# A change to a kernel

A Trainium2 kernel in Tile. Each change is traced through the code before it is run; then its result is given, and at the end why.

## The inputs

From the reference program:

~~~python
D_MODEL = 1024
BATCH = 1
SEQ = 256
DEPTH = 2
HEAD_DIM = 64
A_HEADS = 8
B_HEADS = 4
C_HEADS = 4
A_WIDTH = A_HEADS * HEAD_DIM
B_WIDTH = B_HEADS * HEAD_DIM
C_WIDTH = C_HEADS * HEAD_DIM
MIX_WIDTH = A_WIDTH + B_WIDTH + C_WIDTH
MOBA_BLOCK = 256
MOBA_TOPK = 3
MOBA_QCHUNK = 128
RET_CHUNK = 256
MLSTM_CHUNK = 128
PAD_MULT = 256
CONV_K = 4
RMS_EPS = 1e-6
HEAD_NORM_EPS = 1e-5
ROPE_BASE = 10000.0
SPLIT_SIZES = [A_WIDTH] * 4 + [B_WIDTH] * 4 + [C_WIDTH] * 5 + [C_HEADS, C_HEADS]
N_IN = sum(SPLIT_SIZES)
DEPTH_2 = 1
GRID_W = 64
D_MIX = D_MODEL
N_Q_HEADS = 8
N_KV_HEADS = 2
GQA_GROUP = N_Q_HEADS // N_KV_HEADS
ATTN_W = N_Q_HEADS * HEAD_DIM
KV_W = N_KV_HEADS * HEAD_DIM
LRU_W = D_MIX - ATTN_W
LRU_BLOCKS = 8
LRU_BW = LRU_W // LRU_BLOCKS
LRU_C = 8.0
CONV_W = 4
CONV_PAD_L = 2
ROPE_THETA = 10000.0
ROPE_HALF = HEAD_DIM // 2
Q_BLOCK = 128
N_EXPERTS = 32
TOP_K = 4
D_FF = D_MODEL
SWIGLU_ALPHA = 1.702
SWIGLU_LIMIT = 7.0
MOE_BLOCK = 256
NORM_EPS = 1e-5
def setup_inputs(seed=0):
    out = dict(first_inputs(seed))
    for name, value in second_inputs(seed + 1).items():
        if name != "x":
            out[name + "_2"] = value
    return out
def setup_inputs(seed=0):
    import zlib
    import numpy as np
    out = dict(_drawn_inputs(seed))
    spreads = {}
    factors = {'b_gate_2': 8.0, 'b_up_2': 24.172, 'b_down_2': 8.0}
    for name, (base, spread) in spreads.items():
        noise = np.random.default_rng([zlib.crc32(name.encode()), seed]).standard_normal(out[name].shape)
        drawn = base * np.exp(spread * noise) if base else spread * noise
        out[name] = __import__('jax').numpy.asarray(drawn.astype(out[name].dtype))
    for name, factor in factors.items():
        out[name] = (out[name] * factor).astype(out[name].dtype)
    return out
~~~

## The kernel

This version passes the check below. Parts that the changes do not touch are left out, as marked.

~~~python
from collections import deque
from contextlib import ExitStack
import numpy as np
import concourse.bass as bass
import concourse.tile as tile
from concourse import mybir
F32 = mybir.dt.float32
F32R = mybir.dt.float32r
I32 = mybir.dt.int32
AF = mybir.ActivationFunctionType
OP = mybir.AluOpType
AX = mybir.AxisListType
NEG = -1e30
CAP = 64
LOOK = 3
def _cols(v):
    return np.asarray(v).reshape(-1, 128).T
def _col_layout():
# ... lines 19 to 25 stand in the diff
    return at, off
COLS, NCOLS = _col_layout()
ROWS = {"final": (0, 1024), "final2": (1024, 1024), "gb0": (2048, 8), "gb1": (2056, 8), "qg": (2064, 64),
        "kg": (2128, 64), "br": (2192, 32)}
NROWS = 2224
CST = {}
def _constants():
    f = np.float32
    p = np.arange(128)
    parts = []
    def add(name, a):
        a = np.asarray(a, f).reshape(128, -1)
        CST[name] = (sum(b.shape[1] for b in parts), a.shape[1])
        parts.append(a)
    add("ident", np.eye(128))
    slopes = np.exp2(f(-8.0) * np.arange(1, 9, dtype=f) / f(8)).astype(f)
    def bias(q, k):
# ... lines 43 to 54 left out
    th = (f(1) / (f(10000.0) ** np.linspace(0, 1, 32, dtype=f))).astype(f)
# ... lines 56 to 63 left out
    add("slot", np.tile(np.arange(64), 2)[None, :] + np.zeros((128, 1)))
    add("owner", np.where(p[:, None] // 32 == p[None, :] // 32, p[:, None] % 32, -1))
    return np.ascontiguousarray(np.concatenate(parts, axis=1), dtype=f)
# ... lines 67 to 71 left out
def _prep(i):
# ... lines 73 to 101 left out
    def put(name, v, off=0):
        v = _cols(v)
        c[:, COLS[name][0] + off:COLS[name][0] + off + v.shape[1]] = v
    for l in range(2):
# ... lines 106 to 108 left out
        put(f"cw{l}", a["conv_w"][l])
        put(f"cb{l}", a["conv_b"][l])
    put("n1g", a["norm1_g_2"][0])
    put("final", a["final_norm_w"])
    put("cw2", a["conv_w_2"][0])
    put("cb2", a["conv_b_2"][0])
    put("ba", a["lru_ba_2"][0])
    put("bi", a["lru_bi_2"][0])
    put("lam", a["lru_lam_2"][0])
    put("og", a["attn_out_g_2"][0])
# ... lines 119 to 124 stand in the diff
    z["x"] = np.ascontiguousarray(a["x"].reshape(2, 128, 1024).transpose(1, 0, 2))
    z["const"] = CONST
    return {k: np.ascontiguousarray(v) for k, v in z.items()}
class _Chains:
    def __init__(self):
        self.now, self.chains = 0, []
    def add(self, *steps, after=None):
        if after is not None and after in self.chains:
            after[0].extend(steps)
            return after
        self.chains.append([deque(steps), self.now + steps[0][0]])
        return self.chains[-1]
# ... lines 137 to 142 left out
    def step(self, c):
# ... lines 144 to 148 left out
    def finish(self, c):
        while c in self.chains:
            self.step(c)
# ... lines 152 to 154 left out
def _build(tc, T, out):
    nc = tc.nc
    V, S, G, PE = nc.vector, nc.scalar, nc.gpsimd, nc.tensor
    ctx = ExitStack()
    keep = ctx.enter_context(tc.tile_pool(name="keep", bufs=1))
    small = ctx.enter_context(tc.tile_pool(name="small", bufs=2))
    big = ctx.enter_context(tc.tile_pool(name="big", bufs=1))
    def slot(i, dt=F32):
        return big.tile([128, 2048], dt, name=f"s{i}")
    order, seq = [], []
    def sections(prefix, secs, pairs):
        for n, _, c in secs:
# ... lines 167 to 169 left out
        at = {}
# ... lines 171 to 181 left out
    nsec = len(order)
    for e in range(32):
        order += [(n, (e, h), 512) for n in ("w_gate_2", "w_up_2", "w_down_2") for h in range(4)]
    free, loaded, nxt = deque(), {}, [0]
    def give(*slots):
        free.extend(slots)
        while free and nxt[0] < len(order):
            name, ix, n = order[nxt[0]]
# ... lines 190 to 202 left out
    for hf in range(2):
        nc.sync.dma_start(x[:, hf, :], T["x"][:, hf, :])
    nc.scalar.dma_start(cols, T["cols"])
    ident, before, slots, owner = (cst[:, o:o + 128] for o in range(0, 512, 128))
    give(0, 1, 2, 3)
    one = keep.tile([128, 256], F32, name="one")
    V.memset(one, 1.0)
    rbc = keep.tile([128, 256], F32, name="rbc")
    def col(name, j, n=1):
        return cols[:, COLS[name][0] + j:COLS[name][0] + j + n]
# ... lines 213 to 215 left out
    def load_row(d, name, q=None):
        o, n = ROWS[name]
        (q or nc.scalar).dma_start(d, T["rows"][0:1, o:o + n].to_broadcast([128, n]))
    def sm(name, *shape, dt=F32, bufs=None):
        return small.tile([128, *shape], dt, name=name, bufs=bufs or 2)
    def rsqrt(y, v, n, room=None):
        i, t = room or (sm("rs_i", 20, dt=I32)[:, :n], sm("rs_t", 20)[:, :n])
        V.tensor_scalar(i, v.bitcast(I32), 1, None, op0=OP.arith_shift_right)
        V.tensor_scalar(y.bitcast(I32), i, -1.0, float(0x5F3759DF), op0=OP.mult, op1=OP.add)
        for _ in range(3):
# ... lines 226 to 234 left out
        V.tensor_scalar(s, y, 2.0, None, op0=OP.add)
        V.reciprocal(s, s)
        V.tensor_tensor(s, s, y, op=OP.mult)
        V.tensor_tensor(s2, s, s, op=OP.mult)
# ... lines 239 to 241 left out
        V.scalar_tensor_tensor(p, p, 1.0, s, op0=OP.add, op1=OP.mult)
        V.tensor_scalar(p, p, 2.0, None, op0=OP.mult)
# ... lines 244 to 251 left out
    mid = p1.enter_context(tc.tile_pool(name="mid", bufs=2))
    def bank(tag, bufs=1):
        return ps.tile([128, 512], F32, name=tag, bufs=bufs)
# ... lines 255 to 260 left out
    def two(t):
        return t.rearrange("p (a b) -> p a b", a=2)
    def heads(t):
        return t.rearrange("p (h d) -> p h d", d=64)
    todo = _Chains()
    chunks, done, pos = deque(), {}, [0]
    def split_chunk():
# ... lines 268 to 280 left out
        (V if el == "V" else G).tensor_tensor(lo, w, h.bitcast(F32), op=OP.subtract)
        chunks.append((h, lo))
        done[i] = done.get(i, 0) + 1
        if done[i] == 2:
            release(i)
        pos[0] += 1
    def next_chunk():
# ... lines 288 to 297 stand in the diff
            h, lo = next_chunk()
            for k in range(2):
                kt = 2 * c + k
# ... lines 301 to 303 left out
                todo.turn()
        return t
    def sec_feat(a, s=None):
        t = [pj(s), pj(s)]
        for c in range(4):
            h, lo = next_chunk()
            for k in range(2):
# ... lines 311 to 314 left out
                    mm3(d, h[:, k, f], lo[:, k, f], a[0][:, kt, :], a[1][:, kt, :], kt == 0 and fb % 2 == 0, kt == 7)
                todo.turn()
        return [two(v) for v in t]
# ... lines 318 to 325 stand in the diff
        for i in range(2):
# ... lines 327 to 333 stand in the diff
        for kt in range(8):
            last[0] = PE.transpose(t[kt // 2][:, kt % 2, 128 * hf:128 * hf + 128], x[:, hf, 128 * kt:128 * kt + 128], ident)
        return t
    def x_stats(eps, junk, bc=True, on_act=False):
        ss, r, rh = sm("ss", 2), sm("rr", 2), sm("rh", 2)
        for hf in range(2):
            sum_sq(ss[:, hf:hf + 1], x[:, hf, :], junk[:, hf, :], hf or on_act)
        rstd(r, ss, 2, 1024, eps)
        V.tensor_scalar(rh, r, 0.5, None, op0=OP.mult)
# ... lines 343 to 345 left out
    def spread(r):
        def step():
            t = bank("tr")
# ... lines 349 to 355 stand in the diff
            if j == 2:
                todo.flush()
            for c in range(2):
                h, lo = next_chunk()
                for k in range(2):
                    for hf in range(2):
                        q = slice(128 * hf, 128 * hf + 128)
                        mm3(t[c][hf], yT[0][:, p + k, q], yT[1][:, p + k, q], h[:, k, :], lo[:, k, :], j + k == 0, False)
                    todo.turn()
        todo.flush()
        p, w = pairs[-1], [next_chunk(), next_chunk()]
        for hf in range(2):
# ... lines 368 to 372 left out
        for hf in range(2):
# ... lines 374 to 377 left out
        t = mid.tile([128, 512], F32, name="th")[:, :src.shape[-1]]
        S.activation(t, src, AF.Tanh, scale=0.5)
        V.scalar_tensor_tensor(dst, t, 1.0, src, op0=OP.add, op1=OP.mult)
    def gate2(dst, src, r):
        t = mid.tile([128, 512], F32, name="t2")[:, :src.shape[-1]]
        S.activation(t, src, AF.Copy, scale=r)
        silu2(dst, t)
    def head_norm(y, gate, dst):
        v, g = (u.rearrange("p a (h d) -> p (a h) d", d=64) for u in (y, gate))
        st = {}
        def centre():
            s1 = sm("hn1", 8)
            V.tensor_reduce(s1, v, axis=AX.X, op=OP.add)
            V.tensor_scalar(s1, s1, 1.0 / 64, None, op0=OP.mult)
            V.tensor_tensor(v, v, s1[:, :, None].to_broadcast([128, 8, 64]), op=OP.subtract)
            st["sq"] = mid.tile([128, 512], F32, name="t2")
            S.activation(st["sq"], y.rearrange("p a b -> p (a b)"), AF.Square)
        def scale():
            s2, r = sm("hn2", 8), sm("hn3", 8)
            V.tensor_reduce(s2, heads(st["sq"]), axis=AX.X, op=OP.add)
            rstd(r, s2, 8, 64, 1e-5)
            G.tensor_tensor(g, g, r[:, :, None].to_broadcast([128, 8, 64]), op=OP.mult)
        def gated():
            V.scalar_tensor_tensor(dst, y, 0.5, gate, op0=OP.mult, op1=OP.mult)
        return [(1, centre), (2, scale), (3, gated)]
    s21, s22, s23 = slot(21), slot(22), slot(23)
    decay, mask = s23[:, 0:1536].rearrange("p (h q) -> p h q", h=4), s23[:, 1536:1792]
# ... lines 405 to 419 left out
    def hybrid(l, xt):
        hT, yT = parts(8), parts(10)
        for kt in range(8):
# ... lines 423 to 425 left out
        ysrc = lambda kt, hf: y[:, hf, 128 * kt:128 * kt + 128]
        ygain = lambda kt: col(f"y{l}", kt - 4)
        four = lambda v: v.rearrange("p (a b) -> p a b", a=4)
        t13, t14, t15, t16, t17, t18 = (slot(i) for i in range(13, 19))
        cx, cz = four(t13[:, 0:1024]), four(t13[:, 1024:2048])
        rt, bT = two(t13[:, 0:1024]), four(t13[:, 1024:2048])
        cqk = four(t14[:, 0:1024])
# ... lines 433 to 436 left out
        co, bv, gB = two(t16[:, 0:512]), two(t16[:, 1024:1536]), two(t16[:, 1536:2048])
        wx, gC = t17[:, 0:1536].rearrange("p (h q) -> p h q", h=4), two(t17[:, 1536:2048])
        pp, hc = t18[:, 0:1536].rearrange("p (h q) -> p h q", h=4), two(t18[:, 1536:2048])
        hb = two(t14[:, 1024:1536])
        cv = s22[:, 1152:1672].rearrange("p (a h d) -> p a h d", a=2, h=4)
        st = {}
        def scores_T(pp, kT, qT, factor, w, k0):
            c0, n = (256, 128) if k0 else (0, 256)
            t = [sc(), sc()]
            for i in range(2):
                for b in range(2):
                    p = slice(64 * b, 64 * b + 64)
                    PE.matmul(t[b][:, n * i:n * i + n], kT[p, i, k0:k0 + 128], qT[p, i, k0:256], start=True, stop=True)
            for b in range(2):
                V.scalar_tensor_tensor(pp[:, b::2, c0:c0 + n], two(t[b][:, :2 * n]), factor, w[:, b::2, c0:c0 + n],
                                       op0=OP.mult, op1=OP.mult)
        def mix(pp, d, h, hf, v):
            PE.matmul(d, pp[:, h, 128 * hf:128 * hf + 128], v(0, h), start=True, stop=hf == 0)
            if hf:
# ... lines 456 to 462 stand in the diff
        def conv_act(i):
            silu2(t14[:, 512 * i:512 * i + 512], t13[:, 1024 + 512 * i:1536 + 512 * i])
        def gates1():
            f = st["gz"][:, :, 4:8]
            a, m = (sm(f"ga{k}", 2, 4) for k in range(2))
            V.scalar_tensor_tensor(a, f, -1.0, f, op0=OP.mult, op1=OP.max)
            S.activation(a, a, AF.Exp, scale=-1.0)
# ... lines 470 to 472 left out
        def gates2():
# ... lines 474 to 486 left out
        def gates3():
# ... lines 488 to 495 left out
        def gates4(i):
            t = two(sc())
            uc = st["uc"]
            for j in range(2):
                h = 2 * i + j
                PE.matmul(t[:, j, :], ident[0:4, h:h + 1].to_broadcast([4, 128]), st["sm"][:, 2, :], start=True, stop=True)
            for j in range(2):
                h = 2 * i + j
                V.scalar_tensor_tensor(wx[:, h, 0:256], t[:, j, :], uc[:, h:h + 1], mask, op0=OP.subtract, op1=OP.add)
                V.scalar_tensor_tensor(wx[:, h, 256:384], t[:, j, 128:256], uc[:, 4 + h:5 + h], mask[:, 0:128],
                                       op0=OP.subtract, op1=OP.add)
            S.activation(wx[:, 2 * i:2 * i + 2, :], wx[:, 2 * i:2 * i + 2, :], AF.Exp, scale=-1.0)
# ... lines 508 to 523 left out
        def b_mix():
# ... lines 525 to 573 left out
        for hf in range(2):
# ... lines 575 to 577 left out
        t = sec_feat(hT)
        rb = rbc[:, None, :].to_broadcast([128, 2, 256])
        for i in range(2):
            V.tensor_tensor(cx[:, 2 * i:2 * i + 2, :], t[i], rb, op=OP.mult)
        c_conv = todo.add(*[(1, lambda b=b: conv(b)) for b in range(2)], (1, lambda: conv_act(0)),
                          *[(1, lambda b=b: conv(b)) for b in range(2, 4)], (1, lambda: conv_act(1)))
        t = sec_tok(hT, 264)
        gz = sm("gz", 2, 8)
        st["gz"] = gz
# ... lines 587 to 596 stand in the diff
            s, o = heads(t[hf]), heads(rt[:, hf, :])
            cs = rcos[:, None, 64 * hf:64 * hf + 64].to_broadcast([128, 8, 64])
            sn = rsin[:, None, 64 * hf:64 * hf + 64]
            r1 = mid.tile([128, 512], F32, name="t2")
            V.scalar_tensor_tensor(o, s, r[:, hf:hf + 1], cs, op0=OP.mult, op1=OP.mult)
            for a, b in ((0, 32), (32, 0)):
# ... lines 603 to 611 stand in the diff
        for hf in range(2):
            S.activation(bv[:, hf, :], t[hf][:, 0:256], AF.Copy, scale=r[:, hf:hf + 1])
            gate2(gB[:, hf, :], t[hf][:, 256:512], r[:, hf:hf + 1])
# ... lines 615 to 621 stand in the diff
        t = sec_feat(hT)
        for i in range(2):
            V.tensor_tensor(ak[:, 2 * i:2 * i + 2, :], t[i], rb, op=OP.mult)
        todo.finish(c_b)
        todo.add((1, lambda: a_scores(0, 0)), (2, lambda: a_scores(0, 1)), (2, lambda: a_trans(0, 0, 0)), (1, lambda: a_scores(1, 0)),
                 (1, lambda: a_trans(0, 1, 0)), (2, lambda: a_scores(1, 1)), (1, lambda: a_trans(1, 0, 0)),
                 (1, lambda: a_trans(1, 0, 1)), (1, lambda: a_trans(1, 1, 0)), (1, lambda: a_trans(1, 1, 1)))
        t = sec_tok(hT)
        for hf in range(2):
# ... lines 631 to 633 left out
        for hf in range(2):
# ... lines 635 to 637 left out
    def mixer(xt):
        hT, yT = parts(8), parts(10)
        gain = sm("gain", 8, bufs=1)
        V.tensor_tensor(gain, col("n1g", 0, 8), col("final", 0, 8), op=OP.mult)
        for kt in range(8):
# ... lines 643 to 646 left out
        flat = lambda v: v.rearrange("p a b -> p (a b)")
        t13, t14, t15, t16, t17, t18, t21, t22, t23 = (slot(i) for i in (13, 14, 15, 16, 17, 18, 21, 22, 23))
        cx, xc = four(t13[:, 0:1024]), four(t13[:, 1024:2048])
# ... lines 650 to 653 left out
        hs = [four(t16[:, 1024:2048]), four(t18[:, 0:1024])]
# ... lines 655 to 663 left out
        lam, hb = sm("lam", 3, 8, bufs=1), sm("hb", 2, 8, bufs=1)
# ... lines 665 to 669 left out
        V.tensor_tensor(m4, m4, p, op=OP.add)
        V.tensor_scalar(m4, m4, 4.0, None, op0=OP.mult)
        V.tensor_scalar(lam[:, 2, :], m4, -1.0, None, op0=OP.mult)
        V.tensor_scalar(hb[:, 0, :], col("ba", 0, 8), 0.5, None, op0=OP.mult)
        V.tensor_scalar(hb[:, 1, :], col("bi", 0, 8), 0.5, None, op0=OP.mult)
# ... lines 675 to 685 left out
            V.tensor_scalar(xc[:, b, :], cx[:, b, :], w(2), col("cb2", b), op0=OP.mult, op1=OP.add)
# ... lines 687 to 698 left out
        def scan_in(d):
            a, i, tt, q = flat(la[d]), flat(li[d]), flat(lt[d]), flat(hs[d])
            V.scalar_tensor_tensor(i, i, 1.0, flat(xc), op0=OP.add, op1=OP.mult)
            G.tensor_tensor(q, a, a, op=OP.mult)
            V.scalar_tensor_tensor(tt, q, 1.0, tt, op0=OP.add, op1=OP.mult)
            S.activation(tt, tt, AF.Sqrt, scale=0.25)
            (V if d else G).tensor_tensor(i, i, tt, op=OP.mult)
        def scan(d):
            for b in range(4):
                o = slice(None, None, -1) if d else slice(None)
                V.tensor_tensor_scan(hs[d][:, b, o], la[d][:, b, o], li[d][:, b, o], 0.0, OP.mult, OP.add)
# ... lines 710 to 717 stand in the diff
                for j, h0, n in ((0, 0, 8), (1, 8, 2)):
                    h = slice(h0, h0 + n)
                    V.tensor_tensor(heads(s1[:, hf, :])[:, h, :], v[:, hf, h, :], ct[:, j, hf, :][:, None, :].to_broadcast([128, n, 64]),
# ... lines 721 to 723 left out
                    for b in range(2):
                        V.tensor_tensor(o4[:, :, :, b, :], v4[:, :, :, 1 - b, :], s4[:, None, :, b, :].to_broadcast([128, n, 2, 16]),
                                        op=OP.mult)
                V.tensor_tensor(qk[:, hf, :], s1[:, hf, :], o[:, hf, :], op=OP.add)
            rstd(flat(qn), flat(ss), 20, 64, 1e-6)
            for hf in range(2):
                k = v[:, hf, 8:10, :]
# ... lines 731 to 736 stand in the diff
                    PE.transpose(t[:, o:o + 128], qk[:, hf, 128 * b:128 * b + 128], ident)
            n = len(blocks)
            S.activation(aT[:, blocks[0]:blocks[0] + n, :], t[:, :256 * n].rearrange("p (a b) -> p a b", b=256), AF.Copy,
                         scale=0.125 if blocks[0] < 4 else 1.0)
        def scores(hf, g):
            pr = mid.tile([128, 4, 256], F32, name="apr")
            mx, su = sm("amx", 4), sm("asum", 4, bufs=4)
            st["pr", hf, g], st["sum", hf, g] = pr, su
            for b in range(2):
# ... lines 746 to 751 left out
                for i in range(2):
                    j = 2 * i + b
                    S.activation(pr[:, j, :], t[:, 256 * i:256 * i + 256], AF.Exp, bias=mx[:, j:j + 1],
                                 scale=qn[:, hf, 4 * g + j:4 * g + j + 1], accum_out=su[:, j:j + 1])
# ... lines 756 to 778 left out
        def out_norm(c):
            ss, q = sm("oss", 2), sm(f"orr{c}", 2, bufs=1)
# ... lines 781 to 785 left out
        ysrc = lambda kt, hf: y[:, hf, 128 * kt:128 * kt + 128]
        og = lambda kt: col("og", kt)
# ... lines 788 to 801 left out
        def s_lg():
            t = sec_tok(hT, s="a")
            for hf in range(2):
                g = gl[:, hf, :]
                u, z = (mid.tile([128, 512], F32, name=n) for n in ("t2", "th"))
                S.activation(z, t[hf], AF.Copy, scale=r[:, hf:hf + 1])
                S.activation(u, z, AF.Square)
                V.tensor_scalar(u, u, 0.044715, 1.0, op0=OP.mult, op1=OP.add)
                G.tensor_tensor(u, z, u, op=OP.mult)
                S.activation(u, u, AF.Tanh, scale=0.7978845608028654)
                V.scalar_tensor_tensor(g, u, 1.0, z, op0=OP.add, op1=OP.mult)
# ... lines 813 to 819 stand in the diff
        s_q()
        s_kv()
        s_lx()
# ... lines 823 to 825 left out
        for hf, order in ((0, ((0, 0), (0, 1), (1, 0), (1, 1))), (1, ((0, 0), (1, 0), (1, 1), (0, 1)))):
# ... lines 827 to 843 left out
        scan_in(1)
        scan(1)
        lru_add()
# ... lines 847 to 853 stand in the diff
        for c in (PAIRS2[0] // 4, PAIRS2[2] // 4):
            t = [[pj(), pj()] for _ in range(2)]
            for p in (4 * c, 4 * c + 2):
# ... lines 857 to 869 left out
    def two_norms():
        u, fg, junk = two(slot(12)), slot(23)[:, 0:1024], slot(23)[:, 1024:2048]
        load_row(fg, "final")
        ss, v, q = (sm(n, 4, bufs=1) for n in ("ss4", "v4", "r4"))
        for hf in range(2):
# ... lines 875 to 881 left out
        for hf in range(2):
# ... lines 883 to 885 left out
    def busy(ins, n, t):
        with tc.issue_after(ins.ins) if ins else ExitStack():
            for _ in range(n):
                PE.matmul(t[:, 0:128], one[:, 0:128], one[:, 0:128], start=True, stop=True)
    for l in range(2):
        if not l:
            busy(None, 6, bank("pjb", 2))
        t = x_T(0)
        x_T(1, t)
        if not l:
            busy(last[0], 8, bank("pjb", 2))
        hybrid(l, t)
    t = x_T(0)
    x_T(1, t)
    mixer(t)
    p1.close()
    ps = ctx.enter_context(tc.tile_pool(name="pm", bufs=1, space=bass.MemoryType.PSUM))
    ew = ctx.enter_context(tc.tile_pool(name="ew", bufs=1))
# ... lines 904 to 909 stand in the diff
        t = ew.tile([128, 1024], dt, name="yw")
        return t[:, 0:512], t[:, 512:1024]
    raw = ew.tile([128, 1024], F32, name="yw")[:, 0:512]
    def split_bias():
        S.activation(bias[:, 0], raw, AF.Copy)
        V.tensor_tensor(bias[:, 1], raw, bias[:, 0].bitcast(F32), op=OP.subtract)
    G1, U1, M1, M2 = (bank(n) for n in ("g", "u", "m1", "m2"))
    for t in (G1, U1):
        V.memset(t[:, 256:512], 0.0)
    for t in (M1, M2):
        V.memset(t, 0.0)
    eps = ew.tile([128, 1], F32, name="eps")
    V.memset(eps, 1e-5)
    nc.scalar.dma_start(rbc, T["b_down"])
    def router():
        xT = t23.rearrange("p (k t) -> p k t", k=8)
        wr, br = t22[:, 1024:1280], t22[:, 1280:1312]
        lg, mr = (t22[:, o:o + 72].rearrange("p (a b) -> p a b", a=2) for o in (1312, 1384))
        mask, m8, sel, nv = (t22[:, o:o + n].rearrange("p (a b) -> p a b", a=2)
                             for o, n in ((1456, 64), (1520, 16), (1536, 16), (1552, 4)))
        nc.scalar.dma_start(wr, T["w_router"])
        load_row(br, "br")
        nc.scalar.dma_start(raw, T["bias"])
        r, _ = x_stats(1e-5, xh, False, True)
        tt = [bank(n) for n in ("a00", "a01", "a10", "a11")]
        x_T(0, [two(t) for t in tt])
        x_T(1, [two(t) for t in tt])
        for kt in range(8):
            t = two(tt[kt // 2])[:, kt % 2, :]
            if kt % 2:
                V.tensor_scalar(xT[:, kt, :], t, col("n2g", kt), None, op0=OP.mult)
            else:
                S.activation(xT[:, kt, :], t, AF.Copy, scale=col("n2g", kt))
        for hf in range(2):
            V.tensor_scalar(xh[:, hf, :], x[:, hf, :], r[:, hf:hf + 1], None, op0=OP.mult)
        t = G1
        for hf in range(2):
            for kt in range(8):
                ins = PE.matmul(t[:, 32 * hf:32 * hf + 32], xT[:, kt, 128 * hf:128 * hf + 128], wr.rearrange("p (k e) -> p k e", k=8)[:, kt, :],
# ... lines 949 to 953 left out
        for hf in range(2):
# ... lines 955 to 958 left out
            V.tensor_tensor(mask[:, hf, :], mr[:, hf, 0:32], lg[:, hf, 0:32], op=OP.not_equal)
            V.tensor_scalar(nv[:, hf, 0:1], m8[:, hf, 0:1], -1.0, None, op0=OP.mult)
            S.activation(gates[:, hf, :], lg[:, hf, 0:32], AF.Exp, bias=nv[:, hf, 0:1])
            V.scalar_tensor_tensor(gates[:, hf, :], gates[:, hf, :], 1.0, mask[:, hf, :], op0=OP.mult, op1=OP.mult,
                                   accum_out=nv[:, hf, 1:2])
            V.reciprocal(nv[:, hf, 1:2], nv[:, hf, 1:2])
            V.tensor_scalar(gates[:, hf, :], gates[:, hf, :], nv[:, hf, 1:2], None, op0=OP.mult)
        t = U1
        PE.matmul(t[:, 0:32], before, mask[:, 0, :], start=True, stop=True)
# ... lines 968 to 983 stand in the diff
        hi = ew.tile([128, 2, 64], F32R, name="hj")[:, :, 0:32]
        V.memset(d[:, 0:2, 32:64], 0.0)
        V.tensor_copy(d[:, 0:2, 0:32], rank)
        V.tensor_copy(hi, gates)
        V.tensor_copy(d[:, 2:4, 0:32], hi.bitcast(F32))
        V.tensor_tensor(d[:, 2:4, 32:64], gates, hi.bitcast(F32), op=OP.subtract)
        for k in range(4):
            PE.transpose(t[0:64, 128 * k:128 * k + 128], d[:, k, :], ident)
        V.tensor_copy(rg, t[0:64, :])
        for k in (0, 32):
            V.tensor_copy(sel[k:k + 32, :], ident[k:k + 32, k:k + 32])
    total = [[bank(f"a{hf}{c}") for c in range(2)] for hf in range(2)]
    def last_bias(h):
        if not h:
            gx = ew.tile([128, 256], F32, name="backm").rearrange("p (a q) -> p a q", a=2)
            V.tensor_copy(gx.rearrange("p a (q e) -> p a q e", q=4), gates[:, :, None, :].to_broadcast([128, 2, 4, 32]))
            for hf in range(2):
                PE.transpose(M1[:, 128 * hf:128 * hf + 128], gx[:, hf, :], ident)
            V.tensor_copy(one, M1[:, 0:256])
        for q in (h, h + 2):
            p = slice(32 * q, 32 * q + 32)
# ... lines 1005 to 1052 stand in the diff
        v = V.scalar_tensor_tensor(h, th, 1.0, h, op0=OP.add, op1=OP.mult)
        V.tensor_scalar(th, tt[1], 7.0, -7.0, op0=OP.min, op1=OP.max)
        V.scalar_tensor_tensor(h, th, 1.0, h, op0=OP.add, op1=OP.mult)
        if label:
# ... lines 1057 to 1077 stand in the diff
        return v, a
    def scatter(back, yp, stop=False):
        for hf in range(2):
            for k in range(2):
                for c in range(2):
                    p = slice(64 * c, 64 * c + 64)
                    last[0] = PE.matmul(total[hf][c], back[p, 128 * hf:128 * hf + 128], yp[k][p, :], start=False, stop=stop and k == 1,
                              skip_group_check=True)
# ... lines 1086 to 1120 stand in the diff
        V.tensor_scalar(own, owner, float(e), None, op0=OP.is_equal)
        return own
    own = new_own(0)
# ... lines 1124 to 1175 stand in the diff
        for c in range(2):
            d, o = x[:, hf, 512 * c:512 * c + 512], ss[:, 2 * hf + c:2 * hf + c + 1]
            V.tensor_tensor(d, d, total[hf][c], op=OP.add)
            S.activation(junk, d, AF.Square, accum_out=o)
    for hf in range(2):
        r, i, q = (a[:, hf:hf + 1] for a in (rr, ri, rt))
        for c in range(2):
            V.scalar_tensor_tensor(v[:, hf:hf + 1], ss[:, 2 * hf + c:2 * hf + c + 1], 1.0 / 1024, v[:, hf:hf + 1] if c else eps,
                                   op0=OP.mult, op1=OP.add)
        rsqrt(r, v[:, hf:hf + 1], 1, (i.bitcast(I32), q))
# ... lines 1186 to 1202 left out
~~~

## The check

Each version is built for the chip and then run in the instruction-level simulator with its race detector on. The run must end, and the outputs must be finite and agree with the reference within bounds. A version can fail by a data race, a semaphore race, a deadlock, NaN or inf, wrong values, a read of memory that it has not written, or a refusal by the build. The simulator fills memory that was never written with NaN and refuses most reads of bytes that still belong to an earlier tile. Tile gives a tile its slot at its first write; tiles of one tag take their slots in the order in which the code first writes them, while other ready work may be reordered; a deadlock over slots is found when the kernel is built.

## Change 1, to the kernel above

~~~diff
--- before.py
+++ after.py
@@ -19,7 +19,7 @@
     at, off = {}, 0
     for name, n in (
         ("norm0", 8), ("norm1", 8), ("y0", 4), ("y1", 4), ("cw0", 16), ("cw1", 16), ("cb0", 4), ("cb1", 4),
-        ("slotp", 1), ("n1g", 8), ("final", 8), ("cw2", 16), ("cb2", 4), ("ba", 8), ("bi", 8), ("lam", 8), ("og", 8), ("n2g", 8),
+        ("slotp", 1), ("upper", 1), ("n1g", 8), ("final", 8), ("cw2", 16), ("cb2", 4), ("ba", 8), ("bi", 8), ("lam", 8), ("og", 8), ("n2g", 8),
     ):
         at[name] = (off, n)
         off += n
@@ -119,6 +119,7 @@
     put("og", a["lru_out_g_2"][0], 4)
     put("n2g", a["norm2_g_2"][0])
     put("slotp", np.arange(128) % 64)
+    put("upper", np.arange(128) % 64 // 32)
     z["cols"] = c
     z["rows"] = np.concatenate([a["final_norm_w"], a["final_g_2"], a["gate_bias"][0], a["gate_bias"][1],
                                 a["q_norm_g_2"][0], a["k_norm_g_2"][0], a["b_router_2"][0]])[None, :]
@@ -288,10 +289,11 @@
         while len(chunks) < LOOK and pos[0] < len(seq):
             split_chunk()
         return chunks.popleft()
+    last = [None]
     def mm3(d, ah, al, bh, bl, start, stop):
         PE.matmul(d, ah, bh, start=start, stop=False, skip_group_check=True)
         PE.matmul(d, ah, bl, start=False, stop=False, skip_group_check=True)
-        PE.matmul(d, al, bh, start=False, stop=stop, skip_group_check=True)
+        last[0] = PE.matmul(d, al, bh, start=False, stop=stop, skip_group_check=True)
     def sec_tok(a, n=512, s=None):
         t = [pj(s), pj(s)]
         for c in range(4):
@@ -318,8 +320,11 @@
     def split_T(t, dst, kt, g):
         S.activation(dst[0][:, kt, :], t, AF.Copy, scale=g)
         V.scalar_tensor_tensor(dst[1][:, kt, :], t, g, dst[0][:, kt, :].bitcast(F32), op0=OP.mult, op1=OP.subtract)
-    def to_T(src, dst, kt, gain):
-        t = two(bank("tr"))
+    def to_T(src, dst, kt, gain, n=0):
+        t = bank("tr")
+        if n:
+            busy(last[0], n, t)
+        t = two(t)
         for i in range(2):
             for hf in range(2):
                 PE.transpose(t[:, i, 128 * hf:128 * hf + 128], src(kt + i, hf), ident)
@@ -327,7 +332,6 @@
             split_T(t[:, i, :], dst, kt + i, gain(kt + i) if gain else 1.0)
     def parts(i):
         return [slot(i + k, F32R).rearrange("p (k t) -> p k t", k=8) for k in range(2)]
-    last = [None]
     def x_T(hf, t=None):
         if t is None:
             t = [two(bank("tr")), two(bank("pv")), two(sc()), two(sc())]
@@ -349,7 +353,7 @@
             for hf in range(2):
                 PE.matmul(t[:, 128 * hf:128 * hf + 128], r[:, hf:hf + 1].to_broadcast([128, 128]), ident, start=True, stop=True)
             S.activation(rbc, t[:, 0:256], AF.Copy)
-        todo.add((3, step))
+        todo.add((6, step))
     def out_proj(yT, pairs):
         t = [[pj(), pj()] for _ in range(2)]
         for j, p in enumerate(pairs[:-1]):
@@ -456,7 +460,7 @@
                 PE.matmul(d, pp[:, h, 256:384], v(1, h), start=False, stop=True)
         def conv(b):
             w = lambda j: col(f"cw{l}", 4 * j + b)
-            V.tensor_scalar(cz[:, b, :], cx[:, b, :], w(3), col(f"cb{l}", b), op0=OP.mult, op1=OP.add)
+            S.activation(cz[:, b, :], cx[:, b, :], AF.Identity, scale=w(3), bias=col(f"cb{l}", b))
             for j in range(3):
                 d = cz[:, b, 3 - j:256]
                 V.scalar_tensor_tensor(d, cx[:, b, 0:253 + j], w(j), d, op0=OP.mult, op1=OP.add)
@@ -587,10 +591,10 @@
         for hf in range(2):
             V.scalar_tensor_tensor(gz[:, hf, :], t[hf][:, 256:264], r[:, hf:hf + 1], gbs[:, l, :], op0=OP.mult, op1=OP.add)
             gate2(gC[:, hf, :], t[hf][:, 0:256], r[:, hf:hf + 1])
-        c_gates = todo.add((1, gates1), (3, gates2), (3, gates3), (1, lambda: gates4(0)), (1, lambda: gates4(1)))
+        c_gates = todo.add((1, gates1), (6, gates2), (3, gates3), (1, lambda: gates4(0)), (1, lambda: gates4(1)))
         def c_last():
             todo.add((1, lambda: c_mix(0)), (1, lambda: c_mix(1)), *head_norm(hc, gC, y[:, :, 768:1024]),
-                     (1, lambda: to_T(ysrc, yT, 6, ygain)))
+                     (3, lambda: to_T(ysrc, yT, 6, ygain)))
         t = sec_tok(hT)
         todo.finish(c_conv)
         for hf in range(2):
@@ -603,9 +607,8 @@
                 V.scalar_tensor_tensor(heads(r1)[:, :, a:a + 32], s[:, :, b:b + 32], r[:, hf:hf + 1],
                                        sn[:, :, a:a + 32].to_broadcast([128, 8, 32]), op0=OP.mult, op1=OP.mult)
             G.tensor_tensor(rt[:, hf, :], rt[:, hf, :], r1, op=OP.add)
-        todo.finish(c_gates)
         c_sc = todo.add((1, lambda: scores_T(pp, cqk[:, 2:4, :], cqk[:, 0:2, :], 1.0 / 32, wx, 0)),
-                        (2, lambda: scores_T(pp, cqk[:, 2:4, :], cqk[:, 0:2, :], 1.0 / 32, wx, 128)))
+                        (2, lambda: scores_T(pp, cqk[:, 2:4, :], cqk[:, 0:2, :], 1.0 / 32, wx, 128)), after=c_gates)
         todo.add((2, c_last), after=c_sc)
         st["b_T"] = todo.add((3, lambda: b_T(0)), (1, lambda: b_T(1)))
         t = sec_tok(hT)
@@ -615,7 +618,8 @@
         todo.finish(c_sc)
         c_b = todo.add((1, lambda: scores_T(wx, bT[:, 2:4, :], bT[:, 0:2, :], 1.0, decay, 0)),
                        (2, lambda: scores_T(wx, bT[:, 2:4, :], bT[:, 0:2, :], 1.0, decay, 128)),
-                       (2, b_mix), *head_norm(hb, gB, y[:, :, 512:768]), (1, lambda: to_T(ysrc, yT, 4, ygain)))
+                       (2, b_mix), *head_norm(hb, gB, y[:, :, 512:768]),
+                       (0, lambda: todo.add((3, lambda: to_T(ysrc, yT, 4, ygain)))))
         t = sec_feat(hT)
         for i in range(2):
             V.scalar_tensor_tensor(aq[:, 2 * i:2 * i + 2, :], t[i], 0.125, rb, op0=OP.mult, op1=OP.mult)
@@ -710,8 +714,9 @@
         qn = sm("qn", 2, 10, bufs=1)
         def rope():
             v, (s1, o) = qk.rearrange("p a (h d) -> p a h d", d=64), (two(u[:, 0:1280]) for u in (flat(y), t14))
-            ss, sq = sm("qs", 2, 10, bufs=1), t14[:, 1280:1920]
-            for hf in range(2):
+            ss = sm("qs", 2, 10, bufs=1)
+            for hf in range(2):
+                sq = (t14, flat(y))[hf][:, 1280:1920]
                 S.activation(sq, qk[:, hf, :], AF.Square)
                 V.tensor_reduce(ss[:, hf, :], heads(sq), axis=AX.X, op=OP.add)
             for hf in range(2):
@@ -731,6 +736,8 @@
                 V.tensor_tensor(k, k, qn[:, hf, 8:10, None].to_broadcast([128, 2, 64]), op=OP.mult)
         def rope_T(blocks):
             t = bank("tr")
+            if not blocks[0]:
+                busy(last[0], 9, t)
             for i, b in enumerate(blocks):
                 for hf in range(2):
                     o = 256 * i + 128 * hf
@@ -813,7 +820,7 @@
         def lru_out(hf):
             t = bank("pv")
             for b in range(4):
-                PE.transpose(t[:, 128 * b:128 * b + 128], hs[0][:, b, 128 * hf:128 * hf + 128], ident)
+                last[0] = PE.transpose(t[:, 128 * b:128 * b + 128], hs[0][:, b, 128 * hf:128 * hf + 128], ident)
             V.scalar_tensor_tensor(y[:, hf, 512:1024], t, 0.5, gl[:, hf, :], op0=OP.mult, op1=OP.mult)
         def lru_add():
             V.tensor_tensor(flat(hs[0]), flat(hs[0]), flat(hs[1]), op=OP.add)
@@ -847,7 +854,7 @@
         lru_out(0)
         lru_out(1)
         out_norm(1)
-        to_T(ysrc, yT, 4, og)
+        to_T(ysrc, yT, 4, og, 16)
         to_T(ysrc, yT, 6, og)
         give(8, 9)
         give(13, 14, 15, 16, 17, 18, 21)
@@ -904,6 +911,7 @@
     bias = ew.tile([128, 2, 512], F32R, name="bias")
     gates, rank = (sm(n, 2, 32, bufs=1) for n in ("gates", "rank"))
     count = small.tile([1, 32], I32, name="count", bufs=1)
+    most, place = ew.tile([1, 1], I32, name="most"), ew.tile([128, 32], F32, name="place")
     t22, t23 = slot(22), slot(23)
     xh = slot(12).rearrange("p (a b) -> p a b", a=2)
     def yw(dt):
@@ -968,16 +976,18 @@
         PE.matmul(t[:, 32:64], one[:, 0:128], mask[:, 0, :], start=True, stop=False)
         PE.matmul(t[:, 32:64], before, mask[:, 1, :], start=False, stop=True)
         for hf in range(2):
-            ins = PE.matmul(t[0:1, 64:96], one[:, 0:1], mask[:, hf, :], start=hf == 0, stop=hf == 1)
+            ins = PE.matmul(t[:, 64:96], one[:, 0:128], mask[:, hf, :], start=hf == 0, stop=hf == 1)
         busy(ins, 4, M2)
         V.scalar_tensor_tensor(rank, mask, -1000.0, t[:, 0:64].rearrange("p (a b) -> p a b", a=2), op0=OP.mult, op1=OP.add)
         V.tensor_scalar(rank, rank, 1000.0, None, op0=OP.add)
         V.tensor_copy(count, t[0:1, 64:96])
+        V.tensor_scalar(place, t[:, 64:96], 32.5, -32.0, op0=OP.is_lt, op1=OP.mult)
+        V.tensor_scalar(place, place, col("upper", 0), col("slotp", 0), op0=OP.mult, op1=OP.add)
+        V.tensor_reduce(most, t[0:1, 64:96], axis=AX.X, op=OP.max)
     router()
     gain = cols[:, COLS["n2g"][0]:COLS["n2g"][0] + 8]
-    xTs = [t22[:, o:o + 1024].rearrange("p (k n) -> p k n", k=8) for o in (0, 1024)]
+    xTs = [t22[:, o:o + 512].rearrange("p (k n) -> p k n", k=8) for o in (0, 512)]
     hid, th, hT, hm1 = (t23[:, o:o + 512] for o in range(0, 2048, 512))
-    hot = ew.tile([128, 2, 2, 64], F32, name="hot")
     rg, sel = ew.tile([64, 512], F32R, name="rg"), ew.tile([64, 32], F32R, name="sel")
     def rank_rows():
         t, d = M2, ew.tile([128, 4, 64], F32, name="backm")
@@ -1005,48 +1015,47 @@
             for hf in range(2):
                 PE.matmul(total[hf][q // 2][:, 256 * h:256 * h + 256], one[p, 128 * hf:128 * hf + 128], rbc[p, :], start=False, stop=False,
                           skip_group_check=True)
-    def one_hots(b):
-        for hf in range(2):
-            V.tensor_tensor(hot[:, hf], rank[:, hf, 2 * b:2 * b + 2, None].to_broadcast([128, 2, 64]),
-                            slots[:, None, 0:64].to_broadcast([128, 2, 64]), op=OP.is_equal)
     def places(e, j, at=None):
         t, m = M2, "m" if j > 1 else ""
         g, back = at or (ew.tile([128, 1], F32, name="g" + m, bufs=2), ew.tile([128, 256], F32R, name="back" + m, bufs=1 if j else 2))
         PE.matmul(t, sel[:, e:e + 1].to_broadcast([64, 128]), rg, start=True, stop=True)
-        V.tensor_scalar(back, t[:, 0:256], -64.0 * j, col("slotp", 0), op0=OP.add, op1=OP.is_equal)
+        V.tensor_scalar(back, t[:, 0:256], -64.0 * j, col("slotp", 0) if j else place[:, e:e + 1], op0=OP.add, op1=OP.is_equal)
         V.tensor_tensor_reduce(t[:, 256:512], back.bitcast(F32), t[:, 256:512], 1.0, 0.0, OP.mult, OP.add, g)
         return g, back
-    def pick(b, q):
-        t = M1.rearrange("p (k n) -> p k n", k=4)
-        for i in range(4):
-            kt = 4 * q + i
-            for hf in range(2):
-                last[0] = PE.matmul(t[:, i, :], xh[:, hf, 128 * kt:128 * kt + 128], hot[:, hf].rearrange("p e s -> p (e s)"), start=hf == 0, stop=hf == 1)
-        V.tensor_tensor(xTs[b % 2][:, 4 * q:4 * q + 4, :], t, gain[:, 4 * q:4 * q + 4, None].to_broadcast([128, 4, 128]), op=OP.mult)
-    def pick_more(e, j, xT):
-        r, hj = sm("rj", 2), ew.tile([128, 2, 64], F32, name="hj")
-        V.tensor_scalar(r, rank[:, :, e], -64.0 * j, None, op0=OP.add)
+    def pick(e, j, xT):
+        r, hj = rank[:, :, e], ew.tile([128, 2, 64], F32, name="hot", bufs=2)
+        if j:
+            r = sm("rj", 2)
+            V.tensor_scalar(r, rank[:, :, e], -64.0 * j, None, op0=OP.add)
         for hf in range(2):
             V.tensor_scalar(hj[:, hf, :], slots[:, 0:64], r[:, hf:hf + 1], None, op0=OP.is_equal)
         t = M1.rearrange("p (k n) -> p k n", k=8)
         for kt in range(8):
             for hf in range(2):
-                PE.matmul(t[:, kt, :], xh[:, hf, 128 * kt:128 * kt + 128], hj[:, hf, :], start=hf == 0, stop=hf == 1)
-        xT = xT.rearrange("p (k n) -> p k n", k=8)
+                last[0] = PE.matmul(t[:, kt, :], xh[:, hf, 128 * kt:128 * kt + 128], hj[:, hf, :], start=hf == 0, stop=hf == 1)
         V.tensor_tensor(xT, t, gain[:, :, None].to_broadcast([128, 8, 64]), op=OP.mult)
         return xT
-    def product(t, own, xT, w, m, j, label=None, hint="LikelyTaken"):
-        d = t[:, 256 * j:256 * j + 256]
+    def few(t, own, xT, w, m):
+        d = t[:, 0:256]
         for kt in range(8):
-            if kt == 6:
-                for k in range(2):
-                    PE.matmul(d, own, bias[:, k, 256 * m:256 * m + 256], start=False, stop=False, skip_group_check=True)
             for q in range(4):
                 o = 1024 * (kt % 2) + 256 * q
-                last[0] = PE.matmul(d[32 * q:32 * q + 32, :], xT(kt, j), w[4 * m + kt // 2][:, o:o + 256], start=kt == 0, stop=kt == 7,
+                last[0] = PE.matmul(d[32 * q:32 * q + 32, :], xT[:, kt, 0:32], w[4 * m + kt // 2][:, o:o + 256], start=kt == 0, stop=False,
                                     skip_group_check=True)
-                if label and not kt and not q:
-                    foresee(label, last[0], PEE, hint)
+        for k in range(2):
+            PE.matmul(d, own, bias[:, k, 256 * m:256 * m + 256], start=False, stop=k == 1, skip_group_check=True)
+    def many(t, own, xT, w, m):
+        for kt in range(8):
+            for c in range(2):
+                o = 1024 * (kt % 2) + 512 * c
+                last[0] = PE.matmul(t[64 * c:64 * c + 64, :], xT[:, kt, :], w[4 * m + kt // 2][:, o:o + 512], start=kt == 0, stop=False,
+                                    skip_group_check=True)
+        for part in range(2):
+            for k in range(2):
+                for q in range(4):
+                    o = 32 * (q // 2 * 2 + k)
+                    PE.matmul(t[32 * q:32 * q + 32, 256 * k:256 * k + 256], own[:, o:o + 32], bias[:, part, 256 * m:256 * m + 256],
+                              start=False, stop=part == 1, skip_group_check=True)
     def gated(tt, h, label=None):
         V.tensor_scalar(h, tt[0], 7.0, None, op0=OP.min)
         a = S.activation(th, h, AF.Tanh, scale=0.851)
@@ -1057,21 +1066,23 @@
             foresee(label, v, mybir.EngineType.DVE)
             foresee(label, a, mybir.EngineType.Activation)
     def turned(h, d, t):
-        d = d.rearrange("p (j b q t) -> p j b q t", j=2, b=2, q=4)
         for c in range(4):
             PE.transpose(t[:, 128 * c:128 * c + 128], h[:, 128 * c:128 * c + 128], ident)
-        S.activation(d[:, 0], t[:, 0:256], AF.Copy, scale=0.5)
-        V.tensor_scalar(d[:, 1], t[:, 256:512], 0.5, None, op0=OP.mult)
-        return d
-    def down(a, w, t):
+        S.activation(d[:, 0:256], t[:, 0:256], AF.Copy, scale=0.5)
+        V.tensor_scalar(d[:, 256:512], t[:, 256:512], 0.5, None, op0=OP.mult)
+    def few_down(d, w, t):
+        for q in range(4):
+            for b in range(2):
+                for c in range(2):
+                    o = 64 * c + 32 * b
+                    last[0] = PE.matmul(t[o:o + 32, :], d[:, 128 * b + 32 * q:128 * b + 32 * q + 32],
+                                        w[8 + q][:, 1024 * b + 512 * c:1024 * b + 512 * c + 512], start=q == 0, stop=q == 3, skip_group_check=True)
+    def many_down(d, w, t):
         for kt in range(8):
-            q, b = divmod(kt, 2)
             for c in range(2):
-                for j in range(2):
-                    o = 64 * c + 32 * j
-                    PE.matmul(t[o:o + 32, :], a[:, j, b, q, :], w[8 + q][:, 1024 * b + 512 * c:1024 * b + 512 * c + 512],
-                              start=kt == 0, stop=kt == 7, skip_group_check=True)
-        return t
+                o = 128 * (kt % 4) + 64 * (kt // 4)
+                last[0] = PE.matmul(t[64 * c:64 * c + 64, :], d[:, o:o + 64], w[8 + kt // 2][:, 1024 * (kt % 2) + 512 * c:1024 * (kt % 2) + 512 * c + 512],
+                                    start=kt == 0, stop=kt == 7, skip_group_check=True)
     def weighted(yp, t, g):
         a = S.activation(yp[0], t, AF.Copy, scale=g)
         v = V.scalar_tensor_tensor(yp[1], t, g, yp[0].bitcast(F32), op0=OP.mult, op1=OP.subtract)
@@ -1086,35 +1097,19 @@
     def foresee(label, ins, engine, hint="LikelyTaken"):
         with tc.issue_after(ins.ins):
             tc.mark_branch_hint_location(label, hint=hint, engines=[engine])
-    def rest(e, own, w, n, j):
-        xT, hm = yw(F32)
-        xT = pick_more(e, j, xT)
-        hm = hm if j > 1 else hm1
-        f = lambda kt, k: xT[:, kt, 32 * k:32 * k + 32]
+    def rest(e, own, w, j, hm):
+        xT = pick(e, j, yw(F32)[0].rearrange("p (k n) -> p k n", k=8))
         for m in range(2):
-            product((M1, M2)[m], own, f, w, m, 0)
-        with tc.If(n > CAP * j + 32):
-            for m in range(2):
-                product((M1, M2)[m], own, f, w, m, 1)
+            many((M1, M2)[m], own, xT, w, m)
         gated((M1, M2), hm)
-        if j > 1:
-            g, back = places(e, j)
-            a = turned(hm, th, M1)
-            t = down(a, w, M2)
-            yp = yw(F32R)
-            weighted(yp, t, g)
-            scatter(back, yp)
-        if j < 3:
-            with tc.If(n > CAP * (j + 1)):
-                rest(e, own, w, n, j + 1)
-    one_hots(0)
+    hot_T = lambda e: pick(e, 0, xTs[e % 2])
     rank_rows()
     none = ew.tile([128, 256], F32R, name="backm")[0:1, 0:128]
     V.tensor_scalar(none, ident[0:1, :], 0.0, None, op0=OP.mult)
-    for q in range(2):
-        pick(0, q)
+    hot_T(0)
     split_bias()
-    fr = t22[:, 0:1024]
+    fr = t22[:, 1024:2048]
+    load_row(fr, "final2")
     PEE = mybir.EngineType.PE
     def new_own(e):
         own = ew.tile([128, 128], F32R, name="own", bufs=2)
@@ -1124,52 +1119,68 @@
     for e in range(32):
         i0 = nsec + 12 * e
         w = [loaded[i0 + k][0] for k in range(12)]
-        b, i = divmod(e, 2)
         n = nc.values_load(count[0:1, e:e + 1], min_val=0, max_val=256, skip_runtime_bounds_check_because="a count of 256 tokens")
-        if not i and b < 15:
-            one_hots(b + 1)
-        if e == 30:
-            load_row(fr, "final2")
-        xT = xTs[b % 2][:, :, 64 * i:64 * i + 64]
-        f = lambda kt, k: xT[:, kt, 32 * k:32 * k + 32]
-        product(G1, own, f, w, 0, 0, f"one{e}", n > 32)
+        xT = xTs[e % 2]
+        if not e:
+            for hf in range(2):
+                for c in range(2):
+                    PE.matmul(total[hf][c], none, rg[0:1, :], start=True, stop=False, skip_group_check=True)
+        np = nc.values_load(count[0:1, e:e + 1], engines=[PEE], min_val=0, max_val=256, skip_runtime_bounds_check_because="a count of 256 tokens")
+        with tc.If(np <= 32, label=f"few{e}") as some:
+            for m in range(2):
+                few((G1, U1)[m], own, xT, w, m)
+        with some.Else():
+            for m in range(2):
+                many((G1, U1)[m], own, xT, w, m)
         if e:
             scatter(back, yp)
-        else:
-            for hf in range(2):
-                for c in range(2):
-                    PE.matmul(total[hf][c], none, rg[0:1, :], start=True, stop=False, skip_group_check=True)
         if e in (3, 5):
             last_bias(e // 4)
         g, back = places(e, 0)
-        product(U1, own, f, w, 1, 0)
-        with tc.If(n > 32, label=f"one{e}"):
-            product(G1, own, f, w, 0, 1, f"more{e}")
-            product(U1, own, f, w, 1, 1)
-            with tc.If(n > CAP, label=f"more{e}"):
-                rest(e, own, w, n, 1)
+        with tc.If(n > CAP, label=f"more{e}"):
+            rest(e, own, w, 1, hm1)
         for k in range(8):
             release(i0 + k)
         gated((G1, U1), hid, f"down{e}")
-        if b < 15:
-            pick(b + 1, i)
-            foresee(f"down{e}", last[0], PEE)
-        a = turned(hid, hT, G1)
+        if e < 31:
+            hot_T(e + 1)
+        turned(hid, hT, G1)
         if e < 31:
             next_own = new_own(e + 1)
-        t = down(a, w, U1)
+        with tc.If(np <= 32) as some:
+            few_down(hT, w, U1)
+        with some.Else():
+            many_down(hT, w, U1)
         yp = yw(F32R)
-        v, s = weighted(yp, t, g)
-        foresee(f"one{e + 1}", v, mybir.EngineType.DVE) if e < 31 else None
+        weighted(yp, U1, g)
         with tc.If(n > CAP, label=f"down{e}"):
             scatter(back, yp)
             places(e, 1, (g, back))
-            a = turned(hm1, th, M1)
-            t = down(a, w, M2)
-            weighted(yp, t, g)
+            turned(hm1, th, M1)
+            many_down(th, w, M2)
+            weighted(yp, M2, g)
         for k in range(8, 12):
             release(i0 + k)
         own = next_own
+    n = nc.values_load(most[0:1, 0:1], min_val=0, max_val=256, skip_runtime_bounds_check_because="a count of 256 tokens")
+    with tc.If(n > 2 * CAP, label="many"):
+        scatter(back, yp)
+        room = list(free)[:12]
+        for e in range(32):
+            n = nc.values_load(count[0:1, e:e + 1], min_val=0, max_val=256, skip_runtime_bounds_check_because="a count of 256 tokens")
+            with tc.If(n > 2 * CAP):
+                w = [slot(i) for i in room]
+                for k, (name, ix, _) in enumerate(order[nsec + 12 * e:nsec + 12 * e + 12]):
+                    nc.sync.dma_start(w[k], T[name][ix])
+                own = new_own(e)
+                for j in (2, 3):
+                    rest(e, own, w, j, hid)
+                    turned(hid, hT, M1)
+                    many_down(hT, w, M2)
+                    places(e, j, (g, back))
+                    weighted(yp, M2, g)
+                    scatter(back, yp)
+        V.tensor_scalar(back, back.bitcast(F32), 0.0, None, op0=OP.mult)
     scatter(back, yp, True)
     junk, ss, v, rr, ri, rt = t23[:, 0:512], *(t23[:, o:o + 4] for o in range(512, 532, 4))
     for hf in range(2):
~~~

### Trace

1. The diff, in its order.
 - `_col_layout` and `_prep`: a new column `upper` holding `p % 64 // 32`.
 - `last` moves ahead of `mm3`, which now records its third matmul. `to_T` takes `n` and calls `busy` on its `tr` tile.
 - `spread` and the gate, `c_sc` and `to_T` chains: step delays and `after=` change.
 - `conv`: the first tap moves from VectorE to a ScalarE Identity with pointer scale and bias.
 - `rope`: `sq` alternates between `t14` and `flat(y)`, columns 1280:1920. `rope_T` and `lru_out`: `busy` and `last`.
 - MoE: new tiles `most` and `place`; the count matmul covers 128 rows; `hot` becomes [128,2,64] with two buffers; `xTs` halve to 512 columns each.
 - `product` becomes `few`/`many`, `down` becomes `few_down`/`many_down`, and `rest` loses its recursion.
 - Expert loop: a PE-only value `np` and two If/Else pairs.
 - After the loop: a new `many` block for counts above 128, reusing `yp`, `g`, `back` and the slots in `room`.

2. `conv`. Is `scale=w(3)`, `bias=col(...)` legal? Both are [128,1] fp32 pointer operands, and the Trainium skill's ScalarE page gives `func(scale*in+bias)` with such pointers. The same `cz[:, b, :]` is written, and the VectorE taps follow through Tile's dependencies. Closed.

3. `busy` in `to_T`. It writes `t[:, 0:128]` from `one`, memset to 1.0 long before. The transposes then overwrite that range and the evacuation comes after. `last[0]` has been set by `mm3` or `lru_out` by then. `busy` is defined later in `_build`, but before `hybrid` or `mixer` is called. Closed.

4. `rope`. For hf=0 `sq` is `t14[:,1280:1920]`; for hf=1 it is `flat(y)[:,1280:1920]`. `s1` and `o` use columns 0:1280 of the two tiles, so there is no overlap with them. Attention and `lru_out` write `y` later as one tracked tile. Closed on the printed lines.

5. `c_sc` with `after=c_gates`. If the gates chain is still live, the score steps extend it and run after `gates4(1)`; if not, a new chain starts after it. `todo.finish(c_sc)` then finishes whichever chain is returned. `wx` is therefore written by `gates4` before it is read. Closed.

6. `place`. `t[:, 64:96]` is now filled on all 128 partitions, M=128. A count of 20 gives -32, and a count of 40 gives 0. Then `place * upper + slotp`: row 37 is 37-32=5 for the small count and 37 for the large. Each VectorE instruction takes one PSUM input at most. `most` is reduced from row 0 into int32, and counts are below 2^24. Closed.

7. `few` and `few_down` arithmetic. G1 quadrant q holds hidden columns 256q..256q+255 for 32 tokens. After `turned`, block b column 32q+t holds hidden row 256q+128b+f, and `w[8+q][:, 1024*b+512*c...]` is that K-tile. Outputs land at `64*c+32*b`, so each b keeps a partial sum in its own quadrant. Do the halves get added? With count ≤ 32, `place` maps rows 32..63 to tokens 0..31, and `scatter` contracts over `p = 64c..64c+63`, adding both. Closed.

8. `many` and `many_down`. Rows 64c..64c+63 hold hidden columns 512c..512c+511. The bias block is `q//2*2+k`, which equals 2c+k, the 256-wide block at column 256k. For kt=5, `many_down` takes o=128*1+64=192, which is hidden column 128 of half 1, row 640; `w[10][:, 1024...]` is K-tile 5. Correct.

9. Columns 256:512 after `few`. `gated` reads all 512 columns of G1 and U1. On e=0 those are the memset zeros; later they hold finite data from transposes or earlier products in the same tile. Columns 256:512 of `hT` are written but not read by `few_down`. Closed.

10. The bias matmuls in `many` are F32R with M=32 and output at partition 32q. Are they legal? The PSUM page says float32r matmuls force col_grp=0xf, while the TensorE page ties the output start partition to the column tile. The other F32R products visible here write 128 partitions from 0. The Trainium skill does not say that a builder refuses this form, so it stays an open possibility.

11. `np` as a local name hides numpy inside `_build`. No printed line of `_build` uses numpy, and the left-out lines cannot be judged.

12. Tag `yw` has one buffer: `t = ew.tile([128, 1024], dt, name="yw")` in a pool with `bufs=1`. In loop trip e, `scatter(back, yp)` reads the previous `yp`. Then `rest(e, own, w, 1, hm1)` may take a new `yw` for its `xT`, and `yp = yw(F32R)` takes the next after `rest` has ended. Every old tile is finished before the next one's first write. The `down` block reuses `yp` with no `yw` between. The loop closes.

13. The block after the loop. `yp` is the tile of e=31, written by `weighted(yp, U1, g)`. Inside the If, `scatter(back, yp)` reads it. For e=0, j=2, `rest(e, own, w, j, hid)` runs `xT = pick(e, j, yw(F32)[0]...)`, a second `yw` tile whose first write is the `tensor_tensor` in `pick`. Is the old `yp` finished then? No: the same body continues with `weighted(yp, M2, g)` and `scatter(back, yp)` on the old tile, and `scatter(back, yp, True)` reads it after the If.

14. Can the slot be freed in time? A release depends on all of a tile's accessors, and `yp` has accessors after `pick`. The first write of the new `yw` waits for release of the old `yp`. That release waits for `weighted(yp, M2, g)`, which needs M2 from `many_down`, `turned`, `hid`, `many` and so the very `xT` that `pick` has yet to write. The cycle closes over one slot.

15. Does the data avoid it, if no expert exceeds 128 tokens? The instructions under an If are still scheduled and their slots assigned at build, so runtime counts do not matter. No reassignment of `yp` appears in the block; `yw(F32)` is called anew for each of the 64 `rest` calls.

16. Other tiles in that block. `own` has two buffers, each finished with its expert. `hot` has two. `back` and `g` are passed in through `at`, so no new tile is made. `w = [slot(i) for i in room]` takes slots listed in `free`, whose weights are done. `hid` and `hT` are views of `t23`. Only `yw` is held across a new first write.

17. Weighing. The `yw` cycle follows from printed lines on every schedule and is found when the build assigns slots, before any simulation. The F32R column placement is only possible, though it would be refused earlier if the builder checks it. Everything else traced closes. The forecast is a deadlock over the single `yw` slot between `pick`'s write in `rest` and the later use of `yp`.

Verdict before the run: it deadlocks (chance of passing: 5 in 100).

### Result

The version deadlocked.

~~~text
DeadlockException: Deadlock detected!
Tile yw_16339 (needed by I-16361, InstTensorTensor from kernel.py::1036) is waiting for a slot of tag 'yw' (without tag= or offset=, a tile's tag is its name) of pool 'ew' (bufs=1); all of that tag's slots are held by yw_16250.
If the tiles on a line above must be live at the same time, raise bufs= for their tag or give some of them another tag.
  line 1210, in kernel: with tile.TileContext(nc) as tc:
~~~

## Trying a fix

Steps 13 and 14 name it: yw_16250 is the late `yp`, yw_16339 the `xT` written by I-16361 in `pick`. The idle `xTs` half supplies that room. Separately, `places` overwrites M2 between `many_down` and `weighted` in the new block; it moves up.

~~~diff
--- before.py
+++ after.py
@@ -1099,5 +1099,5 @@
             tc.mark_branch_hint_location(label, hint=hint, engines=[engine])
     def rest(e, own, w, j, hm):
-        xT = pick(e, j, yw(F32)[0].rearrange("p (k n) -> p k n", k=8))
+        xT = pick(e, j, xTs[e % 2])
         for m in range(2):
             many((M1, M2)[m], own, xT, w, m)
@@ -1176,7 +1176,7 @@
                 for j in (2, 3):
                     rest(e, own, w, j, hid)
+                    places(e, j, (g, back))
                     turned(hid, hT, M1)
                     many_down(hT, w, M2)
-                    places(e, j, (g, back))
                     weighted(yp, M2, g)
                     scatter(back, yp)
~~~

`rest` no longer opens a `yw` tile, so `yp` can live past the last block. Its half of `xTs` has the needed 512 columns and was already consumed by expert e; `hot_T(e + 1)` fills the other half. No space is added. The remaining risks are faults hidden behind the deadlock: the 32-row F32R bias products, the PE-only branches, and the slots in `room`, whose handling rests partly on lines left out. Chance of passing: 72 in 100.

The patched version was refused by the build.

~~~text
DOES NOT COMPILE: (Matmult: I-4280)Source Kernel "kernel:"File "kernel.py",line 1057 [INTERNAL_ERROR] [NCC_IXCG864] ISA check failed
 6# 0x0000557EAF95159B in bin/walrus_driver
[cut]
~~~

### A second try, on top of the first

The slot deadlock of the first try is gone; a refusal that it hid now shows. The message blames Matmult I-4280 at line 1057 with NCC_IXCG864. Counted on from line 1036, the `tensor_tensor` in `pick`, line 1057 is the bias product in `many`. Its `own[:, o:o + 32]` and `bias` are F32R, and its output is 32 rows from partition `32 * q`. The Trainium skill's PSUM page says that float32r forces col_grp=0xf, which very likely does not fit a 32-column tile. The change brought this form in; step 10 left it open. In `few`, F32R bias products write 128 rows and F32 products write 32, and neither was named. The repair reads both operands as F32, which keeps the placement, the high and low parts and the space. No other printed F32R product has a narrow output.

~~~diff
--- before.py
+++ after.py
@@ -1055,5 +1055,5 @@
                 for q in range(4):
                     o = 32 * (q // 2 * 2 + k)
-                    PE.matmul(t[32 * q:32 * q + 32, 256 * k:256 * k + 256], own[:, o:o + 32], bias[:, part, 256 * m:256 * m + 256],
+                    PE.matmul(t[32 * q:32 * q + 32, 256 * k:256 * k + 256], own[:, o:o + 32].bitcast(F32), bias[:, part, 256 * m:256 * m + 256].bitcast(F32),
                               start=False, stop=part == 1, skip_group_check=True)
     def gated(tt, h, label=None):
~~~

F32 products with 32 output rows at `32 * q` already stand in `few`, so this form should be accepted. `own` holds 0 or 1, and the two bias parts still sum to the full value. No tile or instruction is added. What remains is a fault behind this refusal, such as a race around the `np` branches, a later product that the build did not reach, or the reused slots after the loop. Chance of passing: 76 in 100.

The patched version passed the check.

The pass confirms the `xTs` repair and that the F32 form of the bias product in `many` is accepted, not why F32R was refused: the col_grp reading stays an inference. The patched version was not run on a chip. Together the patches cure both faults and give up only F32R operands there. Moving `places` was tested alone by no run, and no printed line or message shows that an expert had more than 128 tokens, so the pass need not have executed the body of the last block. A 128-row F32R product with rearranged `own` blocks was another place to mend.

## Why change 1 failed

A slot with `bufs=1` is held until every accessor of its tile has finished, runtime branches included; the message states the holding and the check states the taking at first write. Before the change, `rest` made its own `yp` after `xT` for `j > 1`, and the loop called `rest` after `scatter(back, yp)` and before the next `yp`, so no `yw` tile had to outlive another's first write.

The second fault lay in an operand form. The old `product` put the F32R bias into all 128 rows from partition 0, while `many` put it into 32 rows at `32 * q`. The build refused that product and accepted it with both operands read as F32. The rule borne out is that the 32-row form which passes as F32 cannot be assumed legal as F32R.

On a chip. The build stops while the instructions are being ordered, so no program exists and nothing reaches a chip.

The trace in hindsight. Steps 13 and 14 decided the first failure, and their cycle holds. One link in step 14 is inexact: in change 1 the M2 that `weighted` reads was last written by `places`, whose product comes after `many_down` on M2, so the cycle is the same.

Step 10's doubt was well placed: the build refused that bias product once the deadlock was gone. Step 17 had the order the wrong way round in saying that a refusal would come earlier, since the code generator's check comes after slots are assigned.

"Everything else traced closes" in step 17 also passed over M2. In the last block `places` began a new product there after `many_down` and before `weighted` read it. Step 16's claim that the slots in `room` are done, and part of step 5 on chains, rested on left-out lines; the patched version passed with both unchanged, and with step 11's name `np`.

To carry over. When new code goes on using a tile that was made earlier, in a loop or outside one, check whether it or any helper it calls first-writes another tile of the same tag, with no buffer left over, before the old tile's final use. A deadlock found while ordering says nothing of later stages: an operand form left open stays open.
